# A change to a kernel

A Trainium2 kernel in Tile. Each change is traced through the code before it is run; then its result is given, and at the end why.

## The inputs

From the reference program:

~~~python
D_MODEL = 1024
BATCH = 1
SEQ = 256
DEPTH = 2
MLA_HEADS = 4
MLA_NOPE = 128
MLA_ROPE = 64
MLA_V = 128
MLA_Q_RANK = 384
MLA_KV_RANK = 256
ROPE_THETA = 10000.0
DIFF_HEADS = 4
DIFF_QK = 64
DIFF_V = 2 * DIFF_QK
MIX_WIDTH = MLA_HEADS * MLA_V + DIFF_HEADS * DIFF_V
IN_SIZES = (MLA_Q_RANK, MLA_KV_RANK, MLA_ROPE,
            DIFF_HEADS * 2 * DIFF_QK, DIFF_HEADS * 2 * DIFF_QK, DIFF_HEADS * DIFF_V)
IN_COLS = MLA_Q_RANK + MLA_KV_RANK + MLA_ROPE + 3 * DIFF_HEADS * 2 * DIFF_QK
NUM_BUCKETS = 32
MAX_DISTANCE = 128
D_FF_DENSE = 2816
N_EXPERTS = 8
TOP_K = 2
D_FF_EXPERT = 3584
N_DENSE = (DEPTH + 1) // 2
N_MOE = DEPTH // 2
DN_ALPHA = (2 * DEPTH) ** 0.25
DN_BETA = (8 * DEPTH) ** -0.25
BLOCK_Q = 128
kernel_name = "hybrid_mla_diffattn_deepnorm_moe"
_drawn_inputs = setup_inputs
def setup_inputs(seed: int = 0) -> dict:
    key = jax.random.key(seed)
    ks = jax.random.split(key, 24)
    def nrm(k, shape, scale):
        return jax.random.normal(k, shape, jnp.float32) * scale
    col_scale = jnp.concatenate([jnp.ones((IN_COLS - DIFF_HEADS * DIFF_V,), jnp.float32),
                                 jnp.full((DIFF_HEADS * DIFF_V,), DN_BETA, jnp.float32)])
    return {
        "x": nrm(ks[0], (BATCH, SEQ, D_MODEL), 1.0),
        "rel_bias": nrm(ks[1], (NUM_BUCKETS, DIFF_HEADS), 0.5),
        "w_in": nrm(ks[2], (DEPTH, D_MODEL, IN_COLS), D_MODEL ** -0.5) * col_scale,
        "mla_q_norm": 1.0 + nrm(ks[3], (DEPTH, MLA_Q_RANK), 0.02),
        "mla_kv_norm": 1.0 + nrm(ks[4], (DEPTH, MLA_KV_RANK), 0.02),
        "mla_w_uq": nrm(ks[5], (DEPTH, MLA_Q_RANK, MLA_HEADS * (MLA_NOPE + MLA_ROPE)), MLA_Q_RANK ** -0.5),
        "mla_w_uk": nrm(ks[6], (DEPTH, MLA_KV_RANK, MLA_HEADS * MLA_NOPE), MLA_KV_RANK ** -0.5),
        "mla_w_uv": nrm(ks[7], (DEPTH, MLA_KV_RANK, MLA_HEADS * MLA_V), MLA_KV_RANK ** -0.5 * DN_BETA),
        "diff_lambda": nrm(ks[8], (DEPTH, 4, DIFF_QK), 0.1),
        "diff_norm": 1.0 + nrm(ks[9], (DEPTH, DIFF_V), 0.02),
        "w_o": nrm(ks[10], (DEPTH, MIX_WIDTH, D_MODEL), MIX_WIDTH ** -0.5 * DN_BETA),
        "ln1_g": 1.0 + nrm(ks[11], (DEPTH, D_MODEL), 0.02),
        "ln1_b": nrm(ks[12], (DEPTH, D_MODEL), 0.02),
        "ln2_g": 1.0 + nrm(ks[13], (DEPTH, D_MODEL), 0.02),
        "ln2_b": nrm(ks[14], (DEPTH, D_MODEL), 0.02),
        "ffn_w_gate": nrm(ks[15], (N_DENSE, D_MODEL, D_FF_DENSE), D_MODEL ** -0.5 * DN_BETA),
        "ffn_w_up": nrm(ks[16], (N_DENSE, D_MODEL, D_FF_DENSE), D_MODEL ** -0.5 * DN_BETA),
        "ffn_w_down": nrm(ks[17], (N_DENSE, D_FF_DENSE, D_MODEL), D_FF_DENSE ** -0.5 * DN_BETA),
        "moe_router": nrm(ks[18], (N_MOE, D_MODEL, N_EXPERTS), D_MODEL ** -0.5),
        "moe_w_gate": nrm(ks[19], (N_MOE, N_EXPERTS, D_MODEL, D_FF_EXPERT), D_MODEL ** -0.5 * DN_BETA),
        "moe_w_up": nrm(ks[20], (N_MOE, N_EXPERTS, D_MODEL, D_FF_EXPERT), D_MODEL ** -0.5 * DN_BETA),
        "moe_w_down": nrm(ks[21], (N_MOE, N_EXPERTS, D_FF_EXPERT, D_MODEL), D_FF_EXPERT ** -0.5 * DN_BETA),
    }
def setup_inputs(seed=0):
    import zlib
    import numpy as np
    out = dict(_drawn_inputs(seed))
    spreads = {}
    factors = {'mla_q_norm': 8.0, 'mla_kv_norm': 8.0, 'diff_lambda': 4.604, 'diff_norm': 8.0}
    for name, (base, spread) in spreads.items():
        noise = np.random.default_rng([zlib.crc32(name.encode()), seed]).standard_normal(out[name].shape)
        drawn = base * np.exp(spread * noise) if base else spread * noise
        out[name] = __import__('jax').numpy.asarray(drawn.astype(out[name].dtype))
    for name, factor in factors.items():
        out[name] = (out[name] * factor).astype(out[name].dtype)
    return out
~~~

## The kernel

This version passes the check below. Parts that the changes do not touch are left out, as marked.

~~~python
import math
from contextlib import ExitStack
import numpy as np
import concourse.bass as bass
import concourse.bacc as bacc
import concourse.tile as tile
from concourse import mybir
from concourse.bass_utils import run_bass_kernel_spmd
from concourse.masks import make_identity
F32 = mybir.dt.float32
F32R = mybir.dt.float32r
BF16 = mybir.dt.bfloat16
I32 = mybir.dt.int32
AF = mybir.ActivationFunctionType
ALU = mybir.AluOpType
AX = mybir.AxisListType
PSUM = bass.MemoryType.PSUM
DRAM = bass.MemoryType.DRAM
P = 128
S = 256
D = 1024
KD = D // P
DEPTH = 2
HEADS = 4
NOPE, ROPE = 128, 64
QR, KVR = 384, 256
FF = 2816
E = 8
FE = 3584
RAW, RAW2 = 4, 3
NBUCKET = 32
MAXDIST = 128
ALPHA = (2 * DEPTH) ** 0.25
NEG = -1.0e30
C_KV, C_KR, C_DQ, C_DK, C_DV = 384, 640, 704, 1216, 1728
_INS = ['x', 'rel_bias', 'w_in', 'mla_q_norm', 'mla_kv_norm', 'mla_w_uq', 'mla_w_uk', 'mla_w_uv',
# ... lines 37 to 42 left out
    rope = np.stack([np.cos(ang), np.sin(ang)], axis=1).astype(f)
# ... lines 44 to 55 left out
def bcast(ap, n=P):
    return bass.AP(tensor=ap.tensor, offset=ap.offset, ap=[[0, n]] + [list(d) for d in ap.ap])
def body(ctx, nc, tc, a, out, n_experts=E):
    sync, act, dve, pool, pe = nc.sync, nc.scalar, nc.vector, nc.gpsimd, nc.tensor
    const = ctx.enter_context(tc.tile_pool(name="const", bufs=1))
    raw = ctx.enter_context(tc.tile_pool(name="raw", bufs=RAW))
    dram = ctx.enter_context(tc.tile_pool(name="dram", bufs=1, space=DRAM))
    ident = const.tile([P, P], F32, name="ident")
    make_identity(nc, ident)
    neghalf = const.tile([P, 8], F32, name="neghalf")
    pool.memset(neghalf, -0.5)
    x_sb = const.tile([P, 2, D], F32, name="x_sb")
    def load(ap, src):
        sync.dma_start(ap, src)
        return ap
    def piece(src, parts=1):
        k, n = src.shape[1], src.shape[2]
        t = raw.tile([P, 4096], F32, name="piece")
        v = t[:, :k * n].rearrange("p (a b) -> p a b", b=n)
        for i in range(parts):
            ks = slice(i * k // parts, (i + 1) * k // parts)
            load(v[:, ks], src[:, ks])
        return v
    def rows(ap):
        return ap.rearrange("(k p) f -> p k f", p=P)
    with tc.tile_pool(name="pre", bufs=1) as pre, \
            tc.tile_pool(name="split", bufs=4) as sp, \
            tc.tile_pool(name="work", bufs=1) as wk, \
            tc.tile_pool(name="ps_acc", bufs=4, space=PSUM) as ps_acc, \
            tc.tile_pool(name="ps_mm", bufs=2, space=PSUM) as ps_mm, \
            tc.tile_pool(name="ps_tr", bufs=2, space=PSUM) as ps_tr:
        for t in range(2):
            load(x_sb[:, t], a['x'][0, t * P:(t + 1) * P])
        rope = pre.tile([P, 2, 2, 32], F32, name="rope")
        buck = wk.tile([NBUCKET + 1, 2 * S], F32, name="cT0")
        relb = pre.tile([NBUCKET + 1, HEADS], F32, name="relb")
        lamp = wk.tile([P, DEPTH, 4, 64], F32, name="ropet")
        gq = pre.tile([P, DEPTH, 3], F32, name="gq")
        gkv = pre.tile([P, DEPTH, 2], F32, name="gkv")
        gd = pre.tile([P, DEPTH], F32, name="gd")
        bias = pre.tile([P, HEADS, S], F32, name="bias")
        mask = pre.tile([P, S], F32, name="mask")
        neglam = pre.tile([P, DEPTH], F32, name="neglam")
        pool.memset(relb, 1.0)
        pool.dma_start(relb[:NBUCKET], a['rel_bias'])
        pool.dma_start(buck, a['c_bucket'])
        pool.dma_start(lamp, bcast(a['diff_lambda']))
        pool.dma_start(rope, a['c_rope'].rearrange("(t p) c d -> p t c d", p=P))
        with nc.allow_non_contiguous_dma(reason="a few hundred norm weights"):
            pool.dma_start(gq, a['mla_q_norm'].rearrange("l (k p) -> p l k", p=P))
            pool.dma_start(gkv, a['mla_kv_norm'].rearrange("l (k p) -> p l k", p=P))
            pool.dma_start(gd, a['diff_norm'].rearrange("l p -> p l"))
# ... lines 108 to 110 left out
        def bias_tables():
            tabp = ps_tr.tile([P, 512], F32, name="tr")
            pe.matmul(tabp[:HEADS], relb, buck, start=True, stop=True)
            tab = wk.tile([HEADS, 2 * S], F32, name="cT1")
            dve.tensor_copy(tab, tabp[:HEADS])
            tabd = dram.tile([HEADS, 2 * S], F32, name="tabd")
            pool.dma_start(tabd, tab)
            shifted = wk.tile([P, HEADS, S], F32, name="aT0")
            pool.dma_start(shifted, bass.AP(tensor=tabd.tensor, offset=tabd.offset,
                                            ap=[[1, P], [2 * S, HEADS], [1, S]]))
            flip = wk.tile([P, P], F32, name="do")
            pool.memset(flip, 0.0)
            pool.affine_select(out=flip, in_=flip, compare_op=ALU.not_equal, fill=1.0, base=1 - P,
                               pattern=[[1, P]], channel_multiplier=1)
            for hp in range(2):
                fl = ps_tr.tile([P, 512], F32, name="tr")
                pe.matmul(fl, flip, shifted[:, 2 * hp:2 * hp + 2].rearrange("p h n -> p (h n)"),
                          start=True, stop=True)
                dve.tensor_copy(bias[:, 2 * hp:2 * hp + 2], fl.rearrange("p (h n) -> p h n", h=2))
            lam = wk.tile([P, DEPTH, 2], F32, name="ss")
            lprod = wk.tile([P, DEPTH * 2, 64], F32, name="krr")
            lv = lamp.rearrange("p l (c two) d -> p (l c) two d", two=2)
            dve.tensor_mul(lprod, lv[:, :, 0], lv[:, :, 1])
            dve.tensor_reduce(lam.rearrange("p l c -> p (l c)"), lprod, axis=AX.X, op=ALU.add)
            act.activation(lam, lam, AF.Exp)
            dve.tensor_sub(neglam, lam[:, :, 1], lam[:, :, 0])
            for l in range(DEPTH):
                li = 0.8 - 0.6 * math.exp(-0.3 * l)
                dve.tensor_scalar(neglam[:, l:l + 1], neglam[:, l:l + 1], -li, None, op0=ALU.add)
                dve.tensor_scalar(gd[:, l:l + 1], gd[:, l:l + 1], 1.0 - li, None, op0=ALU.mult)
        def split_into(h, lo, src):
            act.activation(h, src, AF.Copy)
            dve.tensor_sub(lo, src, h.bitcast(F32))
        def split(src):
            k, n = src.shape[1], src.shape[2]
            h = sp.tile([P, 1024], F32R, name="wh")
            lo = sp.tile([P, 1024], F32R, name="wl")
            hv = h[:, :k * n].rearrange("p (a b) -> p a b", b=n)
            lv = lo[:, :k * n].rearrange("p (a b) -> p a b", b=n)
            split_into(hv, lv, src)
            return hv, lv
        def mm3(ps, lt, rt, start, stop):
            pe.matmul(ps, lt[1], rt[0], start=start, stop=False)
            pe.matmul(ps, lt[0], rt[0], start=False, stop=False)
            pe.matmul(ps, lt[0], rt[1], start=False, stop=stop)
        def at(pair, *idx):
            return tuple(p[idx] for p in pair)
        ALL = slice(None)
        TS = [slice(t * P, (t + 1) * P) for t in range(2)]
        xT = [wk.tile([P, KD, S], F32R, name=n) for n in ("xTh", "xTl")]
        def to_xT(t):
            for q in range(2):
                tp = ps_tr.tile([P, 512], F32, name="tr")
                for j in range(4):
                    k = 4 * q + j
                    pe.transpose(tp[:, j * P:(j + 1) * P], x_sb[:, t, k * P:(k + 1) * P], ident)
                split_into(*at(xT, ALL, slice(4 * q, 4 * q + 4), TS[t]), tp.rearrange("p (k n) -> p k n", k=4))
        def power(dst, src, n):
            pool.tensor_tensor(dst, src, neghalf[:, :n], ALU.pow)
        def gain_bias(g, b, l):
            gt = wk.tile([P, D], F32, name="cT0")
            bt = wk.tile([P, D], F32, name="cT1")
            pool.dma_start(gt, bcast(a[g][l]))
            pool.dma_start(bt, bcast(a[b][l]))
            return gt, bt
        def layer_norm(t, gb, src):
            st = wk.tile([P, 2, 6], F32, name="st", bufs=2)
# ... lines 178 to 181 left out
            mv = wk.tile([P, 2], F32, name="mv", bufs=2)
            rs = wk.tile([P, 1], F32, name="rs", bufs=2)
# ... lines 184 to 191 left out
        def proj_T(pc, n, evac):
            for m in range(n):
                w = split(pc[:, :, m * P:(m + 1) * P])
                ps = ps_mm.tile([P, 512], F32, name="mm")
                for k in range(KD):
                    mm3(ps[:, :S], at(w, ALL, k), at(xT, ALL, k), k == 0, k == KD - 1)
                evac(m, ps[:, :S])
        def proj(pc, lT, kt, evac):
            ks, n = pc.shape[1], pc.shape[2]
            pss = [ps_acc.tile([P, 512], F32, name="acc") for _ in range(2)]
            for k0 in range(0, ks, 2):
                kn = min(2, ks - k0)
                w = split(pc[:, k0:k0 + kn])
                for k in range(k0, k0 + kn):
                    for t in range(2):
                        mm3(pss[t][:, :n], at(lT, ALL, kt + k, TS[t]), at(w, ALL, k - k0), k == 0, k == ks - 1)
            for t in range(2):
                evac(t, pss[t][:, :n])
        def copy_to(dst):
            return lambda i, ps: act.activation(dst[:, i], ps, AF.Copy)
        def out_proj(pss, lT, w, wk0, k, t, first, last):
            for hf in range(2):
                mm3(pss[t][hf], at(lT, ALL, k, TS[t]), at(w, ALL, wk0, slice(hf * 512, (hf + 1) * 512)), first, last)
        def mixer(l, begin):
# ... lines 216 to 222 left out
            pukv = raw.tile([P, 4096], F32, name="piece")
# ... lines 224 to 227 left out
            dv = pre.tile([P, 2, 512], F32, name="dv")
            wdv = [split(pdv[:, k:k + 2]) for k in range(0, KD, 2)]
            for t in range(2):
                begin(t)
                ps = ps_mm.tile([P, 512], F32, name="mm")
# ... lines 233 to 235 left out
            dqT = pre.tile([P, HEADS, S], F32, name="qT")
            dkT = pre.tile([P, HEADS, S], F32, name="kT")
            proj_T(pdq, HEADS, copy_to(dqT))
            if l == 0:
                bias_tables()
            proj_T(pdk, HEADS, copy_to(dkT))
            aT = [wk.tile([P, HEADS, S], F32, name=f"aT{kt}") for kt in range(2)]
            def transposed(src, dst, i):
                for kt in range(i + 1):
                    tp = ps_tr.tile([P, 512], F32, name="tr")
                    for h in range(HEADS):
                        pe.transpose(tp[:, h * P:(h + 1) * P], src[:, h, kt * P:(kt + 1) * P], ident)
                    act.activation(dst[kt][:, :, TS[i]], tp.rearrange("p (h n) -> p h n", h=HEADS), AF.Copy)
            def softmax(L, n, kn):
                nm = wk.tile([P, 8], F32, name="nm", bufs=2)
                sm = wk.tile([P, 8], F32, name="sm", bufs=2)
                dve.tensor_reduce(nm[:, :n], L[:, :n, :kn], axis=AX.X, op=ALU.max, negate=True)
                for j in range(n):
                    act.activation(L[:, j, :kn], L[:, j, :kn], AF.Exp, bias=nm[:, j:j + 1], accum_out=sm[:, j:j + 1])
                dve.reciprocal(sm[:, :n], sm[:, :n])
                return sm
            diff_L = []
            for i in range(2):
                kn = (i + 1) * P
                off = (1 - i) * P
                L = wk.tile([P, 8, kn], F32, name=f"L{i}")
                for hp in range(2):
                    pss = [ps_mm.tile([P, 512], F32, name="mm") for _ in range(2)]
                    for hh in range(2):
                        for c in range(2):
                            h, cs = 2 * hp + hh, slice(c * 64, (c + 1) * 64)
                            pe.matmul(pss[c][:, hh * S:hh * S + kn], dqT[cs, h, TS[i]], dkT[cs, h, :kn],
                                      start=True, stop=True)
                    for c in range(2):
                        dve.scalar_tensor_tensor(
                            L[:, 4 * c + 2 * hp:4 * c + 2 * hp + 2, :kn],
                            pss[c].rearrange("p (h n) -> p h n", h=2)[:, :, :kn], 0.125,
                            bias[:, 2 * hp:2 * hp + 2, off:off + kn], op0=ALU.mult, op1=ALU.add)
                sm = softmax(L, 8, kn)
                dve.tensor_scalar(sm[:, 4:8], sm[:, 4:8], neglam[:, l:l + 1], None, op0=ALU.mult)
                for h in range(HEADS):
                    dve.tensor_scalar(L[:, 4 + h, :kn], L[:, 4 + h, :kn], sm[:, 4 + h:5 + h], None, op0=ALU.mult)
                    dve.scalar_tensor_tensor(L[:, h, :kn], L[:, h, :kn], sm[:, h:h + 1], L[:, 4 + h, :kn],
                                             op0=ALU.mult, op1=ALU.add)
                diff_L.append(L)
            cT = [wk.tile([P, 5, S], F32, name=f"cT{j}").bitcast(F32R) for j in range(2)]
            cq = wk.tile([P, 2, QR], F32, name="cq")
            ck = wk.tile([P, 2, KVR + ROPE], F32, name="ck")
            ss = wk.tile([P, 4], F32, name="ss")
            krT = pre.tile([P, S], F32, name="krT")
            junk = wk.tile([P, 512], BF16, name="junk")
            def rotate(dst, src, t, n):
                c = rope[:, t, 0].unsqueeze(1).to_broadcast([P, n, 32])
                s = rope[:, t, 1].unsqueeze(1).to_broadcast([P, n, 32])
                tmp = wk.tile([P, 4, 2, 32], F32, name="ropet")
                sv = src.rearrange("p n (two d) -> p n two d", two=2)
                dv_ = dst.rearrange("p n (two d) -> p n two d", two=2)
                for hf in range(2):
                    dve.tensor_mul(dv_[:, :, hf], sv[:, :, hf], c)
                    dve.tensor_mul(tmp[:, :n, hf], sv[:, :, 1 - hf], s)
                dve.tensor_sub(dv_[:, :, 0], dv_[:, :, 0], tmp[:, :n, 0])
                dve.tensor_add(dv_[:, :, 1], dv_[:, :, 1], tmp[:, :n, 1])
            def ev_cq(t, ps):
                dve.tensor_copy(cq[:, t], ps)
                act.activation(junk[:, :QR], cq[:, t], AF.Square, accum_out=ss[:, t:t + 1])
            def ev_ck(t, ps):
                dve.tensor_copy(ck[:, t], ps)
                act.activation(junk[:, :KVR], ck[:, t, :KVR], AF.Square, accum_out=ss[:, 2 + t:3 + t])
            proj(pcq, xT, 0, ev_cq)
            proj(pkv, xT, 0, ev_ck)
            dve.tensor_scalar(ss[:, :2], ss[:, :2], 1.0 / QR, 1e-6, op0=ALU.mult, op1=ALU.add)
            dve.tensor_scalar(ss[:, 2:], ss[:, 2:], 1.0 / KVR, 1e-6, op0=ALU.mult, op1=ALU.add)
            power(ss, ss, 4)
            krr = wk.tile([P, 2, 2, 64], F32, name="krr")
            for t in range(2):
                dve.tensor_scalar(cq[:, t], cq[:, t], ss[:, t:t + 1], None, op0=ALU.mult)
                dve.tensor_scalar(ck[:, t, :KVR], ck[:, t, :KVR], ss[:, 2 + t:3 + t], None, op0=ALU.mult)
                for j0, n, src, g in ((0, 3, cq, gq), (3, 2, ck, gkv)):
                    tp = ps_tr.tile([P, 512], F32, name="tr")
                    for j in range(n):
                        pe.transpose(tp[:, j * P:(j + 1) * P], src[:, t, j * P:(j + 1) * P], ident)
                    for j in range(n):
                        gj = g[:, l, j:j + 1]
                        act.activation(cT[0][:, j0 + j, TS[t]], tp[:, j * P:(j + 1) * P], AF.Copy, scale=gj)
                        dve.scalar_tensor_tensor(cT[1][:, j0 + j, TS[t]], tp[:, j * P:(j + 1) * P], gj,
                                                 cT[0][:, j0 + j, TS[t]].bitcast(F32), op0=ALU.mult, op1=ALU.subtract)
                rotate(krr[:, t, 0:1], ck[:, t, KVR:].unsqueeze(1), t, 1)
                dve.tensor_copy(krr[:, t, 1], krr[:, t, 0])
                tp = ps_tr.tile([P, 512], F32, name="tr")
                pe.transpose(tp[:, :P], krr[:, t].rearrange("p a b -> p (a b)"), ident)
                dve.tensor_copy(krT[:, TS[t]], tp[:, :P])
            mT = [wk.tile([P, KD, S], F32R, name=n) for n in ("mTh", "mTl")]
            for i in range(2):
                transposed(diff_L[i], aT, i)
                ps = ps_acc.tile([P, 512], F32, name="acc")
                for h in range(HEADS):
                    hs = slice(h * P, (h + 1) * P)
                    for kt in range(i + 1):
                        pe.matmul(ps[:, hs], aT[kt][:, h, TS[i]], dv[:, kt, hs], start=kt == 0, stop=kt == i)
                o = wk.tile([P, HEADS, P], F32, name="do")
                dve.tensor_copy(o.rearrange("p h d -> p (h d)"), ps)
                sq = wk.tile([P, 4], F32, name="sq", bufs=2)
                for h in range(HEADS):
                    act.activation(junk[:, :P], o[:, h], AF.Square, accum_out=sq[:, h:h + 1])
                dve.tensor_scalar(sq, sq, 1.0 / P, 1e-5, op0=ALU.mult, op1=ALU.add)
                power(sq, sq, 4)
                for h in range(HEADS):
                    dve.tensor_scalar(o[:, h], o[:, h], sq[:, h:h + 1], None, op0=ALU.mult)
                tp = ps_tr.tile([P, 512], F32, name="tr")
                for h in range(HEADS):
                    pe.transpose(tp[:, h * P:(h + 1) * P], o[:, h], ident)
                tv = tp.rearrange("p (h n) -> p h n", h=HEADS)
                act.activation(mT[0][:, 4:, TS[i]], tv, AF.Copy, scale=gd[:, l:l + 1])
                dve.scalar_tensor_tensor(mT[1][:, 4:, TS[i]], tv, gd[:, l:l + 1], mT[0][:, 4:, TS[i]].bitcast(F32),
                                         op0=ALU.mult, op1=ALU.subtract)
            qnT = pre.tile([P, HEADS, S], F32, name="qT")
            qrT = pre.tile([P, 2, S], F32, name="qrT")
            knT = pre.tile([P, HEADS, S], F32, name="kT")
            v = pre.tile([P, 2, 512], F32, name="v")
            for h in range(HEADS):
                w = split(puq[:, :, h * 192:h * 192 + P])
                ps = ps_mm.tile([P, 512], F32, name="mm")
# ... lines 358 to 360 left out
            wr = [sp.tile([P, 1024], F32R, name=n)[:, :768].rearrange("p (k h d) -> p k h d", k=3, h=HEADS)
# ... lines 362 to 365 left out
            for t in range(2):
                ps = ps_acc.tile([P, 512], F32, name="acc")
# ... lines 368 to 370 left out
                qr = wk.tile([P, HEADS, 64], F32, name="qr")
                rotate(qr, ps[:, :S].rearrange("p (h d) -> p h d", h=HEADS), t, HEADS)
                tp = ps_tr.tile([P, 512], F32, name="tr")
# ... lines 374 to 378 left out
            for h in range(HEADS):
                hs = slice(h * P, (h + 1) * P)
                ps = ps_mm.tile([P, 512], F32, name="mm")
# ... lines 382 to 385 left out
            mla_L = []
            for i in range(2):
                kn = (i + 1) * P
                off = (1 - i) * P
                L = diff_L[i][:, 4:]
                pss = [ps_mm.tile([P, 512], F32, name="mm") for _ in range(2)]
# ... lines 392 to 405 left out
                sm = softmax(L, 4, kn)
                for h in range(HEADS):
                    dve.tensor_scalar(L[:, h, :kn], L[:, h, :kn], sm[:, h:h + 1], None, op0=ALU.mult)
                mla_L.append(L)
            gb = gain_bias('ln1_g', 'ln1_b', l)
            pss = [[ps_acc.tile([P, 512], F32, name="acc") for _ in range(2)] for _ in range(2)]
# ... lines 412 to 415 left out
            for i in range(2):
                transposed(mla_L[i], aT, i)
                ps = ps_mm.tile([P, 512], F32, name="mm")
# ... lines 419 to 427 left out
            def finish(t):
                layer_norm(t, gb, pss[t])
                to_xT(t)
            return finish
        def dense_ffn(l, begin):
# ... lines 433 to 437 left out
            for c0, cn in chunks:
# ... lines 439 to 441 left out
                hT = [wk.tile([P, 4, S], F32, name=f"aT{j}").bitcast(F32R) for j in range(2)]
                if c0 == 0:
                    w = [[split(p_[:, k:k + 4]) for k in (0, 4)] for p_ in pc]
                    for t in range(2):
                        begin(t)
                        ps = ps_mm.tile([P, 512], F32, name="mm")
                        for m in range(2):
                            for k in range(KD):
                                mm3(ps[:, m * S:(m + 1) * S], at(xT, ALL, k, TS[t]), at(w[m][k // 4], ALL, k % 4),
                                    k == 0, k == KD - 1)
                        sg = wk.tile([P, S], F32, name="sg", bufs=2)
                        act.activation(sg, ps[:, :S], AF.Silu)
                        dve.tensor_mul(sg, sg, ps[:, S:])
                        tp = ps_tr.tile([P, 512], F32, name="tr")
# ... lines 456 to 458 left out
                    pss = [[ps_acc.tile([P, 512], F32, name="acc") for _ in range(2)] for _ in range(2)]
                else:
                    for j in range(cn):
                        ps = ps_mm.tile([P, 512], F32, name="mm")
# ... lines 463 to 466 left out
                        sg = wk.tile([P, S], F32, name="sg", bufs=2)
# ... lines 468 to 480 left out
            def finish(t):
                layer_norm(t, gb, pss[t])
                to_xT(t)
# ... lines 484 to 490 left out
def moe(ctx, nc, tc, a, out, raw, x_sb, ident, neghalf, n_experts):
    sync, act, dve, pool, pe = nc.sync, nc.scalar, nc.vector, nc.gpsimd, nc.tensor
    mc = ctx.enter_context(tc.tile_pool(name="mconst", bufs=1))
    sp = ctx.enter_context(tc.tile_pool(name="msplit", bufs=4))
    wk = ctx.enter_context(tc.tile_pool(name="mwork", bufs=2))
    raw2 = ctx.enter_context(tc.tile_pool(name="raw2", bufs=RAW2))
    ps_g = ctx.enter_context(tc.tile_pool(name="ps_g", bufs=1, space=PSUM))
    ps_y = ctx.enter_context(tc.tile_pool(name="ps_y", bufs=1, space=PSUM))
    ps_t = ctx.enter_context(tc.tile_pool(name="ps_t", bufs=2, space=PSUM))
    rt = mc.tile([P, KD, E], F32, name="rt")
    pool.dma_start(rt, a['moe_router'][0].rearrange("(k p) e -> p k e", p=P))
    iota = mc.tile([P, S], F32, name="iota")
    pool.iota(iota, pattern=[[1, S]], base=0, channel_multiplier=0, allow_small_or_imprecise_dtypes=True)
    iota4 = mc.tile([P, 4, 32], F32, name="iota4")
    pool.iota(iota4, pattern=[[0, 4], [1, 32]], base=P, channel_multiplier=0, allow_small_or_imprecise_dtypes=True)
    tri = mc.tile([P, 2, P], BF16, name="tri")
# ... lines 507 to 509 left out
    low = mc.tile([P, E, E], F32, name="low")
# ... lines 511 to 513 left out
    def split_into(h, lo, src):
        act.activation(h, src, AF.Copy)
        dve.tensor_sub(lo, src, h.bitcast(F32))
    xT = raw2.tile([P, 4096], F32, name="piece")[:, :KD * S].rearrange("p (k n) -> p k n", k=KD)
    for t in range(2):
        for q in range(2):
            tp = ps_t.tile([P, 512], F32, name="tp")
# ... lines 521 to 529 left out
    lg = mc.tile([P, 2, E], F32, name="lg")
    for t in range(2):
        ps = ps_t.tile([P, 512], F32, name="tp")
# ... lines 533 to 535 left out
    cmp = mc.tile([P, 2, E, E], F32, name="cmp")
    eq = mc.tile([P, 2, E, E], F32, name="eq")
    rank = mc.tile([P, 2, E], F32, name="rank")
    maskf = mc.tile([P, 2, E], F32, name="maskf")
    maskb = mc.tile([P, 2, E], BF16, name="maskb")
    gate = mc.tile([P, 2, E], F32, name="gate")
    nv = mc.tile([P, 4], F32, name="nv")
# ... lines 543 to 552 left out
    ps = ps_t.tile([P, 512], F32, name="tp")
# ... lines 554 to 558 left out
    pos = mc.tile([P, 2, E], F32, name="pos")
    dve.tensor_copy(pos.rearrange("p t e -> p (t e)"), ps[:, :2 * E])
    cnti = mc.tile([P, E], I32, name="cnti")
# ... lines 562 to 571 left out
    acc = mc.tile([P, 2, D], F32, name="acc")
    for t in range(2):
        dve.tensor_scalar(acc[:, t], x_sb[:, t], ALPHA, None, op0=ALU.mult)
    NC = FE // 512
    xg2 = mc.tile([P, KD, P], F32, name="xg2")
    h2 = mc.tile([P, 512], F32, name="h2")
    hT2 = mc.tile([P, 512], F32, name="hT2")
    y2 = [ps_y.tile([P, 512], F32, name=f"y2{m}") for m in range(2)]
    def gather(e, off, store):
        oh = wk.tile([P, 2, P], F32, name="oh", bufs=1)
# ... lines 582 to 584 left out
        for q in range(2):
            tp = ps_t.tile([P, 512], F32, name="tp")
# ... lines 587 to 592 left out
    def start(e):
        xg = [wk.tile([P, KD, P], F32R, name=n) for n in ("xgh", "xgl")]
        gather(e, 0, lambda ks, tp: split_into(xg[0][:, ks], xg[1][:, ks], tp))
        return xg, weights_back(e, iota[:, :P])
    def weights_back(e, slots, name="sc", bufs=2):
        so = wk.tile([P, 2, P], F32, name="so", bufs=1)
        tp = ps_t.tile([P, 512], F32, name="tp")
        for t in range(2):
            dve.tensor_scalar(so[:, t], slots, pos[:, t, e:e + 1], gate[:, t, e:e + 1],
                              op0=ALU.is_equal, op1=ALU.mult)
            pe.transpose(tp[:, t * P:(t + 1) * P], so[:, t], ident)
        sc = wk.tile([P, S], F32, name=name, bufs=bufs)
        act.activation(sc, tp[:, :S], AF.Copy)
        return sc
    turn = [0]
    def load(src):
        t = (raw if turn[0] % (RAW + RAW2) < RAW else raw2).tile([P, 4096], F32, name="piece")
        turn[0] += 1
        v = t.rearrange("p (a b) -> p a b", b=src.shape[2])
        sync.dma_start(v, src)
        return v
    def split(src, n):
        h = sp.tile([P, 1024], F32R, name="wh")
        lo = sp.tile([P, 1024], F32R, name="wl")
        hv = h.rearrange("p (a b) -> p a b", b=n)
        lv = lo.rearrange("p (a b) -> p a b", b=n)
        split_into(hv, lv, src)
        return hv, lv
    def mm3(ps, lt, rt, start, stop):
        pe.matmul(ps, lt[1], rt[0], start=start, stop=False)
        pe.matmul(ps, lt[0], rt[0], start=False, stop=False)
        pe.matmul(ps, lt[0], rt[1], start=False, stop=stop)
    def up(w, xg, between):
        ps = [ps_g.tile([P, 512], F32, name=f"gu{m}") for m in range(2)]
        sg = wk.tile([P, 512], F32, name="sg", bufs=1)
        h = wk.tile([P, 512], F32, name="h")
# ... lines 629 to 638 left out
    def turned(h):
        tp = ps_t.tile([P, 512], F32, name="tp")
        for j in range(4):
            pe.transpose(tp[:, j * P:(j + 1) * P], h[:, j * P:(j + 1) * P], ident)
        hT = [wk.tile([P, 512], F32R, name=n, bufs=1) for n in ("hTh", "hTl")]
        split_into(hT[0], hT[1], tp)
        return hT
    def down(c, w, hT, y):
        for j in range(4):
            s = split(w[:, j:j + 1], D)
            js = slice(j * P, (j + 1) * P)
            for hf in range(2):
                hs = slice(hf * 512, (hf + 1) * 512)
                mm3(y[hf], (hT[0][:, js], hT[1][:, js]), (s[0][:, 0, hs], s[1][:, 0, hs]),
                    c == 0 and j == 0, c == NC - 1 and j == 3)
    def scatter(sc, y):
        ysb = wk.tile([P, 2, 512], F32, name="ysb", bufs=1)
        act.activation(ysb[:, 0], y[0], AF.Copy)
        dve.tensor_copy(ysb[:, 1], y[1])
        for t in range(2):
            for hf in range(2):
                ps = ps_t.tile([P, 512], F32, name="tp")
                pe.matmul(ps, sc[:, t * P:(t + 1) * P], ysb[:, hf], start=True, stop=True)
                o = acc[:, t, hf * 512:(hf + 1) * 512]
                dve.tensor_add(o, o, ps)
    def up2(w, few):
        ps = [ps_t.tile([P, 512], F32, name="tp") for m in range(2)]
# ... lines 666 to 676 left out
    def down2(c, w, few):
        n = 1 if few else 4
        tp = ps_t.tile([P, 512], F32, name="tp")
# ... lines 680 to 682 left out
        for hf in range(2):
# ... lines 684 to 709 left out
    for e in range(n_experts):
# ... lines 711 to 714 left out
        y = [ps_y.tile([P, 512], F32, name=f"y{m}") for m in range(2)]
# ... lines 716 to 730 left out
    g = sp.tile([P, D], F32, name="wh")
    b = sp.tile([P, D], F32, name="wl")
    pool.dma_start(g, bcast(a['ln2_g'][1]))
    pool.dma_start(b, bcast(a['ln2_b'][1]))
    for t in range(2):
        st = wk.tile([P, 2, 6], F32, name="st")
        mv = wk.tile([P, 2], F32, name="mv")
        rs = wk.tile([P, 1], F32, name="rs")
        for hf in range(2):
# ... lines 740 to 746 left out
def kernel(**inputs):
    nc = bacc.Bacc("TRN2", target_bir_lowering=False, num_devices=1)
    arrays, aps = {}, {}
    given = {name: np.ascontiguousarray(inputs[name]) for name in _INS}
    for name, v in {**given, **constants()}.items():
        arrays[f"in_{name}_dram"] = v
        aps[name] = nc.dram_tensor(f"in_{name}_dram", v.shape, mybir.dt.from_np(v.dtype), kind="ExternalInput").ap()
    out = nc.dram_tensor("out_0_dram", (1, S, D), F32, kind="ExternalOutput").ap()
    with tile.TileContext(nc) as tc, ExitStack() as ctx:
        body(ctx, nc, tc, aps, out)
    r = run_bass_kernel_spmd(nc, [arrays], core_ids=[0])
    return r.results[0]["out_0_dram"]
~~~

## The check

Each version is built for the chip and then run in the instruction-level simulator with its race detector on. The run must end, and the outputs must be finite and agree with the reference within bounds. A version can fail by a data race, a semaphore race, a deadlock, NaN or inf, wrong values, a read of memory that it has not written, or a refusal by the build. The simulator fills memory that was never written with NaN and refuses most reads of bytes that still belong to an earlier tile. Tile gives a tile its slot at its first write; tiles of one tag take their slots in the order in which the code first writes them, while other ready work may be reordered; a deadlock over slots is found when the kernel is built.

## Change 1, to the kernel above

~~~diff
--- before.py
+++ after.py
@@ -86,10 +86,11 @@
             tc.tile_pool(name="ps_tr", bufs=2, space=PSUM) as ps_tr:
         for t in range(2):
             load(x_sb[:, t], a['x'][0, t * P:(t + 1) * P])
+        early = act
         rope = pre.tile([P, 2, 2, 32], F32, name="rope")
         buck = wk.tile([NBUCKET + 1, 2 * S], F32, name="cT0")
         relb = pre.tile([NBUCKET + 1, HEADS], F32, name="relb")
-        lamp = wk.tile([P, DEPTH, 4, 64], F32, name="ropet")
+        lamp = wk.tile([P, DEPTH, 4, 64], F32, name="aT1")
         gq = pre.tile([P, DEPTH, 3], F32, name="gq")
         gkv = pre.tile([P, DEPTH, 2], F32, name="gkv")
         gd = pre.tile([P, DEPTH], F32, name="gd")
@@ -97,14 +98,14 @@
         mask = pre.tile([P, S], F32, name="mask")
         neglam = pre.tile([P, DEPTH], F32, name="neglam")
         pool.memset(relb, 1.0)
-        pool.dma_start(relb[:NBUCKET], a['rel_bias'])
-        pool.dma_start(buck, a['c_bucket'])
-        pool.dma_start(lamp, bcast(a['diff_lambda']))
-        pool.dma_start(rope, a['c_rope'].rearrange("(t p) c d -> p t c d", p=P))
+        early.dma_start(relb[:NBUCKET], a['rel_bias'])
+        early.dma_start(buck, a['c_bucket'])
+        early.dma_start(lamp, bcast(a['diff_lambda']))
+        early.dma_start(rope, a['c_rope'].rearrange("(t p) c d -> p t c d", p=P))
         with nc.allow_non_contiguous_dma(reason="a few hundred norm weights"):
-            pool.dma_start(gq, a['mla_q_norm'].rearrange("l (k p) -> p l k", p=P))
-            pool.dma_start(gkv, a['mla_kv_norm'].rearrange("l (k p) -> p l k", p=P))
-            pool.dma_start(gd, a['diff_norm'].rearrange("l p -> p l"))
+            early.dma_start(gq, a['mla_q_norm'].rearrange("l (k p) -> p l k", p=P))
+            early.dma_start(gkv, a['mla_kv_norm'].rearrange("l (k p) -> p l k", p=P))
+            early.dma_start(gd, a['diff_norm'].rearrange("l p -> p l"))
         pool.memset(mask, 0.0)
         pool.affine_select(out=mask[:, P:], in_=mask[:, P:], compare_op=ALU.is_ge, fill=NEG, base=0,
                            pattern=[[-1, P]], channel_multiplier=1)
@@ -128,7 +129,7 @@
                           start=True, stop=True)
                 dve.tensor_copy(bias[:, 2 * hp:2 * hp + 2], fl.rearrange("p (h n) -> p h n", h=2))
             lam = wk.tile([P, DEPTH, 2], F32, name="ss")
-            lprod = wk.tile([P, DEPTH * 2, 64], F32, name="krr")
+            lprod = wk.tile([P, DEPTH * 2, 64], F32, name="ropet")
             lv = lamp.rearrange("p l (c two) d -> p (l c) two d", two=2)
             dve.tensor_mul(lprod, lv[:, :, 0], lv[:, :, 1])
             dve.tensor_reduce(lam.rearrange("p l c -> p (l c)"), lprod, axis=AX.X, op=ALU.add)
@@ -149,6 +150,17 @@
             lv = lo[:, :k * n].rearrange("p (a b) -> p a b", b=n)
             split_into(hv, lv, src)
             return hv, lv
+        UNITS = ["qT", "kT", "v", "L0", "L1a", "L1b", "cq", "rk"]
+        def unit(name):
+            return wk.tile([P, 1024], F32, name=name)
+        def split_units(srcs):
+            out_ = []
+            for i, src in enumerate(srcs):
+                pair = [unit(UNITS[2 * i + j])[:, :].rearrange("p (a b) -> p a b", b=src.shape[2]).bitcast(F32R)
+                        for j in range(2)]
+                split_into(*pair, src)
+                out_.append(tuple(pair))
+            return out_
         def mm3(ps, lt, rt, start, stop):
             pe.matmul(ps, lt[1], rt[0], start=start, stop=False)
             pe.matmul(ps, lt[0], rt[0], start=False, stop=False)
@@ -226,15 +238,62 @@
             w_o = rows(a['w_o'][l])
             pwo = {1: piece(w_o[:, 4:8]), 0: piece(w_o[:, 0:4])}
             dv = pre.tile([P, 2, 512], F32, name="dv")
-            wdv = [split(pdv[:, k:k + 2]) for k in range(0, KD, 2)]
+            wdv = split_units([pdv[:, k:k + 2] for k in range(0, KD, 2)])
             for t in range(2):
                 begin(t)
                 ps = ps_mm.tile([P, 512], F32, name="mm")
                 for k in range(KD):
                     mm3(ps, at(xT, ALL, k, TS[t]), at(wdv[k // 2], ALL, k % 2), k == 0, k == KD - 1)
                 act.activation(dv[:, t], ps, AF.Copy)
-            dqT = pre.tile([P, HEADS, S], F32, name="qT")
-            dkT = pre.tile([P, HEADS, S], F32, name="kT")
+            cT = [wk.tile([P, 5, S], F32, name=f"cT{j}").bitcast(F32R) for j in range(2)]
+            cq = unit("cq")[:, :2 * QR].rearrange("p (t n) -> p t n", t=2)
+            ck = wk.tile([P, 2, KVR], F32, name="ck")
+            ss = wk.tile([P, 4], F32, name="ss")
+            rk = unit("rk")
+            qrT = rk[:, :512].rearrange("p (j n) -> p j n", j=2)
+            krT = rk[:, 512:768]
+            def rotate(dst, src, t, n):
+                c = rope[:, t, 0].unsqueeze(1).to_broadcast([P, n, 32])
+                s = rope[:, t, 1].unsqueeze(1).to_broadcast([P, n, 32])
+                tmp = wk.tile([P, 4, 2, 32], F32, name="ropet")
+                sv = src.rearrange("p n (two d) -> p n two d", two=2)
+                dv_ = dst.rearrange("p n (two d) -> p n two d", two=2)
+                for hf in range(2):
+                    dve.tensor_mul(dv_[:, :, hf], sv[:, :, hf], c)
+                    dve.tensor_mul(tmp[:, :n, hf], sv[:, :, 1 - hf], s)
+                dve.tensor_sub(dv_[:, :, 0], dv_[:, :, 0], tmp[:, :n, 0])
+                dve.tensor_add(dv_[:, :, 1], dv_[:, :, 1], tmp[:, :n, 1])
+            raw_c = [None] * 4
+            def square_sum(i0, dst, n):
+                def f(t, ps):
+                    raw_c[i0 + t] = ps
+                    act.activation(dst[:, t, :n], ps[:, :n], AF.Square, accum_out=ss[:, i0 + t:i0 + t + 1])
+                return f
+            proj(pkv, xT, 0, square_sum(2, ck, KVR))
+            proj(pcq, xT, 0, square_sum(0, cq, QR))
+            dve.tensor_scalar(ss[:, :2], ss[:, :2], 1.0 / QR, 1e-6, op0=ALU.mult, op1=ALU.add)
+            dve.tensor_scalar(ss[:, 2:], ss[:, 2:], 1.0 / KVR, 1e-6, op0=ALU.mult, op1=ALU.add)
+            power(ss, ss, 4)
+            krr = wk.tile([P, 2, 2, 64], F32, name="qr")
+            for t in range(2):
+                dve.tensor_scalar(cq[:, t], raw_c[t], ss[:, t:t + 1], None, op0=ALU.mult)
+                dve.tensor_scalar(ck[:, t, :KVR], raw_c[2 + t][:, :KVR], ss[:, 2 + t:3 + t], None, op0=ALU.mult)
+                for j0, n, src, g in ((0, 3, cq, gq), (3, 2, ck, gkv)):
+                    tp = ps_tr.tile([P, 512], F32, name="tr")
+                    for j in range(n):
+                        pe.transpose(tp[:, j * P:(j + 1) * P], src[:, t, j * P:(j + 1) * P], ident)
+                    for j in range(n):
+                        gj = g[:, l, j:j + 1]
+                        act.activation(cT[0][:, j0 + j, TS[t]], tp[:, j * P:(j + 1) * P], AF.Copy, scale=gj)
+                        dve.scalar_tensor_tensor(cT[1][:, j0 + j, TS[t]], tp[:, j * P:(j + 1) * P], gj,
+                                                 cT[0][:, j0 + j, TS[t]].bitcast(F32), op0=ALU.mult, op1=ALU.subtract)
+                rotate(krr[:, t, 0:1], raw_c[2 + t][:, KVR:].unsqueeze(1), t, 1)
+                dve.tensor_copy(krr[:, t, 1], krr[:, t, 0])
+                tp = ps_tr.tile([P, 512], F32, name="tr")
+                pe.transpose(tp[:, :P], krr[:, t].rearrange("p a b -> p (a b)"), ident)
+                dve.tensor_copy(krT[:, TS[t]], tp[:, :P])
+            dqT = unit("qT").rearrange("p (h n) -> p h n", h=HEADS)
+            dkT = unit("kT").rearrange("p (h n) -> p h n", h=HEADS)
             proj_T(pdq, HEADS, copy_to(dqT))
             if l == 0:
                 bias_tables()
@@ -246,19 +305,23 @@
                     for h in range(HEADS):
                         pe.transpose(tp[:, h * P:(h + 1) * P], src[:, h, kt * P:(kt + 1) * P], ident)
                     act.activation(dst[kt][:, :, TS[i]], tp.rearrange("p (h n) -> p h n", h=HEADS), AF.Copy)
-            def softmax(L, n, kn):
-                nm = wk.tile([P, 8], F32, name="nm", bufs=2)
-                sm = wk.tile([P, 8], F32, name="sm", bufs=2)
-                dve.tensor_reduce(nm[:, :n], L[:, :n, :kn], axis=AX.X, op=ALU.max, negate=True)
-                for j in range(n):
-                    act.activation(L[:, j, :kn], L[:, j, :kn], AF.Exp, bias=nm[:, j:j + 1], accum_out=sm[:, j:j + 1])
-                dve.reciprocal(sm[:, :n], sm[:, :n])
+            def softmax(L):
+                nm = wk.tile([P, 4], F32, name="nm", bufs=4)
+                sm = wk.tile([P, 4], F32, name="sm", bufs=4)
+                dve.tensor_reduce(nm, L, axis=AX.X, op=ALU.max, negate=True)
+                for h in range(HEADS):
+                    act.activation(L[:, h], L[:, h], AF.Exp, bias=nm[:, h:h + 1], accum_out=sm[:, h:h + 1])
+                dve.reciprocal(sm, sm)
                 return sm
             diff_L = []
             for i in range(2):
                 kn = (i + 1) * P
                 off = (1 - i) * P
-                L = wk.tile([P, 8, kn], F32, name=f"L{i}")
+                if i == 0:
+                    L0 = unit("L0").rearrange("p (c h n) -> p c h n", c=2, h=HEADS)
+                    L = [L0[:, c] for c in range(2)]
+                else:
+                    L = [unit(n).rearrange("p (h n) -> p h n", h=HEADS) for n in ("L1a", "L1b")]
                 for hp in range(2):
                     pss = [ps_mm.tile([P, 512], F32, name="mm") for _ in range(2)]
                     for hh in range(2):
@@ -268,90 +331,20 @@
                                       start=True, stop=True)
                     for c in range(2):
                         dve.scalar_tensor_tensor(
-                            L[:, 4 * c + 2 * hp:4 * c + 2 * hp + 2, :kn],
+                            L[c][:, 2 * hp:2 * hp + 2],
                             pss[c].rearrange("p (h n) -> p h n", h=2)[:, :, :kn], 0.125,
                             bias[:, 2 * hp:2 * hp + 2, off:off + kn], op0=ALU.mult, op1=ALU.add)
-                sm = softmax(L, 8, kn)
-                dve.tensor_scalar(sm[:, 4:8], sm[:, 4:8], neglam[:, l:l + 1], None, op0=ALU.mult)
+                s1, s0 = softmax(L[1]), softmax(L[0])
+                dve.tensor_scalar(s1, s1, neglam[:, l:l + 1], None, op0=ALU.mult)
                 for h in range(HEADS):
-                    dve.tensor_scalar(L[:, 4 + h, :kn], L[:, 4 + h, :kn], sm[:, 4 + h:5 + h], None, op0=ALU.mult)
-                    dve.scalar_tensor_tensor(L[:, h, :kn], L[:, h, :kn], sm[:, h:h + 1], L[:, 4 + h, :kn],
+                    hs = slice(h, h + 1)
+                    dve.tensor_scalar(L[1][:, h], L[1][:, h], s1[:, hs], None, op0=ALU.mult)
+                    dve.scalar_tensor_tensor(L[0][:, h], L[0][:, h], s0[:, hs], L[1][:, h],
                                              op0=ALU.mult, op1=ALU.add)
                 diff_L.append(L)
-            cT = [wk.tile([P, 5, S], F32, name=f"cT{j}").bitcast(F32R) for j in range(2)]
-            cq = wk.tile([P, 2, QR], F32, name="cq")
-            ck = wk.tile([P, 2, KVR + ROPE], F32, name="ck")
-            ss = wk.tile([P, 4], F32, name="ss")
-            krT = pre.tile([P, S], F32, name="krT")
-            junk = wk.tile([P, 512], BF16, name="junk")
-            def rotate(dst, src, t, n):
-                c = rope[:, t, 0].unsqueeze(1).to_broadcast([P, n, 32])
-                s = rope[:, t, 1].unsqueeze(1).to_broadcast([P, n, 32])
-                tmp = wk.tile([P, 4, 2, 32], F32, name="ropet")
-                sv = src.rearrange("p n (two d) -> p n two d", two=2)
-                dv_ = dst.rearrange("p n (two d) -> p n two d", two=2)
-                for hf in range(2):
-                    dve.tensor_mul(dv_[:, :, hf], sv[:, :, hf], c)
-                    dve.tensor_mul(tmp[:, :n, hf], sv[:, :, 1 - hf], s)
-                dve.tensor_sub(dv_[:, :, 0], dv_[:, :, 0], tmp[:, :n, 0])
-                dve.tensor_add(dv_[:, :, 1], dv_[:, :, 1], tmp[:, :n, 1])
-            def ev_cq(t, ps):
-                dve.tensor_copy(cq[:, t], ps)
-                act.activation(junk[:, :QR], cq[:, t], AF.Square, accum_out=ss[:, t:t + 1])
-            def ev_ck(t, ps):
-                dve.tensor_copy(ck[:, t], ps)
-                act.activation(junk[:, :KVR], ck[:, t, :KVR], AF.Square, accum_out=ss[:, 2 + t:3 + t])
-            proj(pcq, xT, 0, ev_cq)
-            proj(pkv, xT, 0, ev_ck)
-            dve.tensor_scalar(ss[:, :2], ss[:, :2], 1.0 / QR, 1e-6, op0=ALU.mult, op1=ALU.add)
-            dve.tensor_scalar(ss[:, 2:], ss[:, 2:], 1.0 / KVR, 1e-6, op0=ALU.mult, op1=ALU.add)
-            power(ss, ss, 4)
-            krr = wk.tile([P, 2, 2, 64], F32, name="krr")
-            for t in range(2):
-                dve.tensor_scalar(cq[:, t], cq[:, t], ss[:, t:t + 1], None, op0=ALU.mult)
-                dve.tensor_scalar(ck[:, t, :KVR], ck[:, t, :KVR], ss[:, 2 + t:3 + t], None, op0=ALU.mult)
-                for j0, n, src, g in ((0, 3, cq, gq), (3, 2, ck, gkv)):
-                    tp = ps_tr.tile([P, 512], F32, name="tr")
-                    for j in range(n):
-                        pe.transpose(tp[:, j * P:(j + 1) * P], src[:, t, j * P:(j + 1) * P], ident)
-                    for j in range(n):
-                        gj = g[:, l, j:j + 1]
-                        act.activation(cT[0][:, j0 + j, TS[t]], tp[:, j * P:(j + 1) * P], AF.Copy, scale=gj)
-                        dve.scalar_tensor_tensor(cT[1][:, j0 + j, TS[t]], tp[:, j * P:(j + 1) * P], gj,
-                                                 cT[0][:, j0 + j, TS[t]].bitcast(F32), op0=ALU.mult, op1=ALU.subtract)
-                rotate(krr[:, t, 0:1], ck[:, t, KVR:].unsqueeze(1), t, 1)
-                dve.tensor_copy(krr[:, t, 1], krr[:, t, 0])
-                tp = ps_tr.tile([P, 512], F32, name="tr")
-                pe.transpose(tp[:, :P], krr[:, t].rearrange("p a b -> p (a b)"), ident)
-                dve.tensor_copy(krT[:, TS[t]], tp[:, :P])
-            mT = [wk.tile([P, KD, S], F32R, name=n) for n in ("mTh", "mTl")]
-            for i in range(2):
-                transposed(diff_L[i], aT, i)
-                ps = ps_acc.tile([P, 512], F32, name="acc")
-                for h in range(HEADS):
-                    hs = slice(h * P, (h + 1) * P)
-                    for kt in range(i + 1):
-                        pe.matmul(ps[:, hs], aT[kt][:, h, TS[i]], dv[:, kt, hs], start=kt == 0, stop=kt == i)
-                o = wk.tile([P, HEADS, P], F32, name="do")
-                dve.tensor_copy(o.rearrange("p h d -> p (h d)"), ps)
-                sq = wk.tile([P, 4], F32, name="sq", bufs=2)
-                for h in range(HEADS):
-                    act.activation(junk[:, :P], o[:, h], AF.Square, accum_out=sq[:, h:h + 1])
-                dve.tensor_scalar(sq, sq, 1.0 / P, 1e-5, op0=ALU.mult, op1=ALU.add)
-                power(sq, sq, 4)
-                for h in range(HEADS):
-                    dve.tensor_scalar(o[:, h], o[:, h], sq[:, h:h + 1], None, op0=ALU.mult)
-                tp = ps_tr.tile([P, 512], F32, name="tr")
-                for h in range(HEADS):
-                    pe.transpose(tp[:, h * P:(h + 1) * P], o[:, h], ident)
-                tv = tp.rearrange("p (h n) -> p h n", h=HEADS)
-                act.activation(mT[0][:, 4:, TS[i]], tv, AF.Copy, scale=gd[:, l:l + 1])
-                dve.scalar_tensor_tensor(mT[1][:, 4:, TS[i]], tv, gd[:, l:l + 1], mT[0][:, 4:, TS[i]].bitcast(F32),
-                                         op0=ALU.mult, op1=ALU.subtract)
-            qnT = pre.tile([P, HEADS, S], F32, name="qT")
-            qrT = pre.tile([P, 2, S], F32, name="qrT")
-            knT = pre.tile([P, HEADS, S], F32, name="kT")
-            v = pre.tile([P, 2, 512], F32, name="v")
+            qnT = unit("qT").rearrange("p (h n) -> p h n", h=HEADS)
+            knT = unit("kT").rearrange("p (h n) -> p h n", h=HEADS)
+            v = unit("v").rearrange("p (t n) -> p t n", t=2)
             for h in range(HEADS):
                 w = split(puq[:, :, h * 192:h * 192 + P])
                 ps = ps_mm.tile([P, 512], F32, name="mm")
@@ -383,11 +376,35 @@
                     mm3(ps[:, :S], at(w, ALL, k, hs), at(cT, ALL, 3 + k), k == 0, k == 1)
                 act.activation(knT[:, h], ps[:, :S], AF.Copy)
             proj(puv, cT, 3, copy_to(v))
+            mT = [wk.tile([P, KD, S], F32R, name=n) for n in ("mTh", "mTl")]
+            for i in range(2):
+                transposed(diff_L[i][0], aT, i)
+                ps = ps_acc.tile([P, 512], F32, name="acc")
+                for h in range(HEADS):
+                    hs = slice(h * P, (h + 1) * P)
+                    for kt in range(i + 1):
+                        pe.matmul(ps[:, hs], aT[kt][:, h, TS[i]], dv[:, kt, hs], start=kt == 0, stop=kt == i)
+                o = wk.tile([P, HEADS, P], F32, name="do")
+                pv = ps.rearrange("p (h d) -> p h d", h=HEADS)
+                sq = wk.tile([P, 4], F32, name="sq", bufs=2)
+                for h in range(HEADS):
+                    act.activation(o[:, h], pv[:, h], AF.Square, accum_out=sq[:, h:h + 1])
+                dve.tensor_scalar(sq, sq, 1.0 / P, 1e-5, op0=ALU.mult, op1=ALU.add)
+                power(sq, sq, 4)
+                for h in range(HEADS):
+                    dve.tensor_scalar(o[:, h], pv[:, h], sq[:, h:h + 1], None, op0=ALU.mult)
+                tp = ps_tr.tile([P, 512], F32, name="tr")
+                for h in range(HEADS):
+                    pe.transpose(tp[:, h * P:(h + 1) * P], o[:, h], ident)
+                tv = tp.rearrange("p (h n) -> p h n", h=HEADS)
+                act.activation(mT[0][:, 4:, TS[i]], tv, AF.Copy, scale=gd[:, l:l + 1])
+                dve.scalar_tensor_tensor(mT[1][:, 4:, TS[i]], tv, gd[:, l:l + 1], mT[0][:, 4:, TS[i]].bitcast(F32),
+                                         op0=ALU.mult, op1=ALU.subtract)
             mla_L = []
             for i in range(2):
                 kn = (i + 1) * P
                 off = (1 - i) * P
-                L = diff_L[i][:, 4:]
+                L = diff_L[i][1]
                 pss = [ps_mm.tile([P, 512], F32, name="mm") for _ in range(2)]
                 for hp in range(2):
                     os = [pss[hh][:, hp * S:hp * S + kn] for hh in range(2)]
@@ -403,9 +420,9 @@
                         pss[hh].rearrange("p (h n) -> p h n", h=2)[:, :, :kn],
                         (NOPE + ROPE) ** -0.5, mask[:, off:off + kn].unsqueeze(1).to_broadcast([P, 2, kn]),
                         op0=ALU.mult, op1=ALU.add)
-                sm = softmax(L, 4, kn)
+                sm = softmax(L)
                 for h in range(HEADS):
-                    dve.tensor_scalar(L[:, h, :kn], L[:, h, :kn], sm[:, h:h + 1], None, op0=ALU.mult)
+                    dve.tensor_scalar(L[:, h], L[:, h], sm[:, h:h + 1], None, op0=ALU.mult)
                 mla_L.append(L)
             gb = gain_bias('ln1_g', 'ln1_b', l)
             pss = [[ps_acc.tile([P, 512], F32, name="acc") for _ in range(2)] for _ in range(2)]
@@ -441,13 +458,13 @@
                 pd = piece(wd[:, c0:c0 + cn])
                 hT = [wk.tile([P, 4, S], F32, name=f"aT{j}").bitcast(F32R) for j in range(2)]
                 if c0 == 0:
-                    w = [[split(p_[:, k:k + 4]) for k in (0, 4)] for p_ in pc]
+                    w = split_units([p_[:, k:k + 4] for p_ in pc for k in (0, 4)])
                     for t in range(2):
                         begin(t)
                         ps = ps_mm.tile([P, 512], F32, name="mm")
                         for m in range(2):
                             for k in range(KD):
-                                mm3(ps[:, m * S:(m + 1) * S], at(xT, ALL, k, TS[t]), at(w[m][k // 4], ALL, k % 4),
+                                mm3(ps[:, m * S:(m + 1) * S], at(xT, ALL, k, TS[t]), at(w[2 * m + k // 4], ALL, k % 4),
                                     k == 0, k == KD - 1)
                         sg = wk.tile([P, S], F32, name="sg", bufs=2)
                         act.activation(sg, ps[:, :S], AF.Silu)
~~~

### Trace

1. The diff, in order.
- Hunk 1: `early = act`. `lamp` goes from tag `ropet` to `aT1` (2 KiB per partition). `buck` stays in `cT0`.
- Hunk 2: seven input DMAs move from the pool queue to the act queue.
- Hunk 3: `lprod` goes from tag `krr` to `ropet` (1 KiB).
- Hunk 4: `unit` and `split_units` use eight 4 KiB tags in `wk`, which has `bufs=1`.
- Hunk 5: `wdv` goes through the units. The cq/ck projections, normalisation, `cT` and `krT` move ahead of `proj_T(pdq...)` and `bias_tables()`. `raw_c` keeps four `acc` PSUM tiles. `krr` takes tag `qr`.
- Hunk 6: `softmax` takes 4 columns, with `bufs=4`.
- Hunk 7: `L` becomes a list of units. The old cq block goes. `qnT`, `knT` and `v` become units.
- Hunk 8: the diff attention output moves after `proj(puv...)`, and `junk` is gone.
- Hunks 9 and 10: the MLA logits use `diff_L[i][1]`, with no `:kn`.
- Hunk 11: the dense first chunk uses `split_units`, indexed `w[2 * m + k // 4]`.

2. Early loads. The act queue is a hardware-DGE queue; no cast or accumulate is involved, since destinations and the named inputs are F32. The Trainium skill's DMA page reserves transpose for HWDGE and cast and accumulate for SWDGE, so plain loads from act are legal. `relb` is filled by `pool.memset(relb, 1.0)` and then partly overwritten from act. Both writes go to one tile, so Tile orders them by its tracked write-after-write dependency.

3. `lamp` in `aT1`. Later writers of that tag are `aT[1]` in `transposed` and `hT` in the dense layer. The last read of `lamp` is `dve.tensor_mul(lprod, lv[:, :, 0], lv[:, :, 1])` in `bias_tables`, which the code places before any `aT` write. `lprod` takes `ropet` after the `rotate` temporaries of the krr loop, which are dead by then. Neither holds anything back.

4. `split_units` shapes. `pdv[:, k:k+2]` is 2 × 512 = 1024 elements, and four sources fill units 0 to 7. The dense source is 4 × 256 = 1024, and list order m0k0, m0k4, m1k0, m1k4 matches `2 * m + k // 4`. The hi half is rounded through an F32R view and read back by `h.bitcast(F32)`. Units `cq` and `rk` hold `wdv[3]` until the second `begin(t)` trip; the next `cq` tile is written later in the code.

5. PSUM `acc`. `proj(pkv...)` takes two tiles and `proj(pcq...)` two, which is the pool's 4. All four stay live until `dve.tensor_scalar(cq[:, t], raw_c[t], ...)`, the matching ck line and `rotate`. No other `acc` tile is asked for between. `rotate` reads `raw_c[2 + t][:, KVR:]`, columns 256 to 319 of a 320-column slice, with one PSUM operand per DVE instruction, which the PSUM page allows.

6. Does moving `cT` forward disturb the tags it shares? Three names use `cT0`: `buck` (the c_bucket load, first writer), `cT[0]`, and later `gain_bias`. `cT1` is used by `cT[1]` and by `tab` in `bias_tables`. The pool has one slot per tag.

In layer 0, `buck` is written by `early.dma_start(buck, a['c_bucket'])`. Its only reader is `pe.matmul(tabp[:HEADS], relb, buck, ...)` in `bias_tables`, now called after the cT block. So `act.activation(cT[0][:, j0 + j, TS[t]], tp[...])` at t = 0, j = 0 cannot take the slot until that matmul has run.

7. Can that matmul run ahead? Its operands are ready early. Its output is `tabp`, tag `tr`, with two slots, and first writes of one tag follow code order. Before `tabp` come the cT-block `tr` tiles: t = 0 gives cq (A), ck (B) and krr (C); t = 1 gives three more; `tabp` is the seventh. A is released only after its cT readers finish, and the first of them waits for `buck`'s slot. B is in the same state. C finds both slots held, so `tabp` cannot be written. The ring is cT[0] write → release of `buck` → `tabp` matmul → `tr` slot → release of A → cT[0] write. Nothing outside it can break it: `buck` has no other reader and the tag no second buffer.

8. A second ring, independently of `tr`. `tab` is first written after `cT[1]` in the same one-slot tag, so `dve.tensor_copy(tab, tabp[:HEADS])` waits until `cT[1]` is dead. Its readers include the `knT` matmuls, for which `at(cT, ALL, 3 + k)` takes both halves, and `proj(puv, cT, 3, copy_to(v))`. `knT` needs unit `kT`, held by `dkT` until the diff logits matmuls end. Those need `mm` slots, which are freed by the `scalar_tensor_tensor` that reads `bias`. `bias` comes from `shifted`, from `tabd`, from `tab`. This closes too. In the earlier version `bias_tables()` came before any `cT` write, so neither ring existed.

9. Remaining places. `softmax` over whole `L` is right because `L0[:, c]` is 128 wide and the L1 units 256 wide. `s1` is scaled by `neglam` before use, as earlier. In the moved diff-output block, `o[:, h]` is first square scratch, then overwritten from `pv` on the tracked tile. `diff_L[i][0]` and `[1]` stay apart. The `pkv`/`pcq` load order is in lines not printed, so it is left open. SBUF growth is small: cq and rk each add 1 KiB, against the dropped `junk`, `krr`, smaller `ck` and smaller `ropet`.

10. Weighing. The two slot cycles in layer 0 stand on printed lines and hold on every schedule, because first writes of a tag keep code order. Nothing else found fails, and slot allocation at build time comes before any simulated read. The forecast is a deadlock over `cT0`/`tr` (and `cT1`), reported while the kernel is built.

Verdict before the run: it deadlocks (chance of passing: 4 in 100).

### Result

The version deadlocked.

~~~text
DeadlockException: Deadlock detected!
Tile cT0_235 (needed by I-387, InstActivation from kernel.py::287) is waiting for a slot of tag 'cT0' (without tag= or offset=, a tile's tag is its name) of pool 'work' (bufs=1); all of that tag's slots are held by cT0_92.
Tile tr_408 (needed by I-409, InstMatmult from kernel.py::293) is waiting for a slot of tag 'tr' (without tag= or offset=, a tile's tag is its name) of pool 'ps_tr' (bufs=2); all of that tag's slots are held by tr_383, tr_393.
Tile piece_1266 (needed by I-1267, InstDMACopy from kernel.py::69) is waiting for a slot of tag 'piece' (without tag= or offset=, a tile's tag is its name) of pool 'raw' (bufs=4); all of that tag's slots are held by piece_129, piece_131, piece_134, piece_136.
Tile wh_862 (needed by I-864, InstActivation from kernel.py::143) is waiting for a slot of tag 'wh' (without tag= or offset=, a tile's tag is its name) of pool 'split' (bufs=4); all of that tag's slots are held by wh_802, wh_817, wh_832, wh_847.
Tile mm_723 (needed by I-725, InstMatmult from kernel.py::330) is waiting for a slot of tag 'mm' (without tag= or offset=, a tile's tag is its name) of pool 'ps_mm' (bufs=2); all of that tag's slots are held by mm_715, mm_716.
If the tiles on a line above must be live at the same time, raise bufs= for their tag or give some of them another tag.
  line 772, in kernel: with tile.TileContext(nc) as tc, ExitStack() as ctx:
~~~

## Trying a fix

Steps 7 and 8 found this. Tile cT0_235 waits for cT0_92, which is buck, and tr_408, which is tabp, waits for tr_383 and tr_393. The mm, wh and piece lines queue behind them. A repair must finish buck and tab before cT; moving the call cures both rings.

~~~diff
--- before.py
+++ after.py
@@ -264,4 +264,6 @@
                 dve.tensor_sub(dv_[:, :, 0], dv_[:, :, 0], tmp[:, :n, 0])
                 dve.tensor_add(dv_[:, :, 1], dv_[:, :, 1], tmp[:, :n, 1])
+            if l == 0:
+                bias_tables()
             raw_c = [None] * 4
             def square_sum(i0, dst, n):
@@ -296,6 +298,4 @@
             dkT = unit("kT").rearrange("p (h n) -> p h n", h=HEADS)
             proj_T(pdq, HEADS, copy_to(dqT))
-            if l == 0:
-                bias_tables()
             proj_T(pdk, HEADS, copy_to(dkT))
             aT = [wk.tile([P, HEADS, S], F32, name=f"aT{kt}") for kt in range(2)]
~~~

With `bias_tables()` ahead of both projections, `buck`, `tab`, `tabp` and the two `fl` tiles are first written before any `cT` or cT-block `tr` tile, and none waits for a later one. `lam` precedes `ss`, and `lprod` precedes the `rotate` temporaries, so those one-slot tags also stay in order. No tile is added. What remains is a fault that the build failure hid, in values or in a left-out line that uses the new views. Chance of passing: 88 in 100.

The patched version passed the check.

The run confirms that the moved call removes the deadlock in the check; no chip run was made. It cures the fault. It gives up freedom in the `tr` order: `tabp` and both `fl` tiles now precede the cT block's six. "`tr_408`, which is `tabp`" is false: I-409 is the krr transpose. "A repair must finish buck and tab before cT" is too strong: other tags for `buck` and `tab` are another place, not run.

## Why change 1 failed

The rule, stated under the check above, is that a tile gets its slot at first write, in code order within a tag; a one-slot tag therefore needs the last reader of its earlier tile to be able to run before the next tile's first write. `bufs=1` for `cT0` and `bufs=2` for `tr` come from the code. In the kernel before the change, the `bias_tables()` call stood ahead of every `cT` write.

On a chip. The build stops while the instructions are being ordered, so no program exists and nothing reaches a chip.

The trace in hindsight. The forecast was right. Steps 6 and 7 decided it, and I-387 and I-409 confirm both of its blocked points.

Two steps are false in their words. Step 1 numbers the hunks up to 11, but the diff has ten: `L` becomes a list at the end of hunk 6, `diff_L[i][1]` comes in hunk 8, and the dense first chunk is hunk 10. Step 6 says "The pool has one slot per tag". The default is one, and it holds for `cT0` and `cT1`, but `nm` and `sm` have `bufs=4` and `st`, `mv`, `rs`, `sg` and `sq` have `bufs=2`. Step 6's list for `cT1` also leaves out `bt` of `gain_bias`.

Step 8's second ring, through `tab` and `cT1`, follows from printed lines but the message does not name it; on its own it was not run. The patched version does not have it, since `tab` comes first there. Step 9 left the `pcq`/`pkv` loads open; the patched version keeps the changed projection order and passed.

To carry over. When a block is moved ahead of a call, list every earlier tile that shares a one-slot tag with the block's tiles and mark those whose last reader now comes after the block's first write. That order alone is no deadlock, since a ready reader may run ahead. It is one if that reader, or anything it needs, waits for a slot, such as a `tr` tile's, and the waiting block holds all of that tag's slots until its own blocked write has run. Do the same for the call's own tiles, such as `tab`, that now take a tag after the block.
